# A change to a kernel

A Trainium2 kernel in Tile. Each change is traced through the code before it is run; then its result is given, and at the end why.

## The inputs

From the reference program:

~~~python
D_MODEL = 1024
BATCH = 1
SEQ = 1024
DEPTH = 2
N_META = 16
BLOCK = 128
PAD = BLOCK - N_META
MLA_HEADS = 8
MLA_NOPE = 64
MLA_ROPE = 32
MLA_QK = MLA_NOPE + MLA_ROPE
MLA_V = 64
Q_LORA = 384
KV_LORA = 256
ROPE_BASE = 10000.0
FOX_HEADS = 8
FOX_DIM = 64
CONV_WIDTH = 3
D_FF = 4 * D_MODEL
EPS = 1e-6
NEG = -1e30
N_EVEN = (DEPTH + 1) // 2
N_ODD = DEPTH // 2
ATTN_SPLITS = (Q_LORA, KV_LORA, MLA_ROPE, FOX_HEADS * FOX_DIM, FOX_HEADS * FOX_DIM, FOX_HEADS * FOX_DIM, FOX_HEADS)
ATTN_IN = Q_LORA + KV_LORA + MLA_ROPE + 3 * FOX_HEADS * FOX_DIM + FOX_HEADS
MIX_OUT = MLA_HEADS * MLA_V + FOX_HEADS * FOX_DIM
kernel_name = "hybrid_mla_fox_shortconv_trunk"
_drawn_inputs = setup_inputs
def setup_inputs(seed: int = 0) -> dict:
    key = jax.random.key(seed)
    ks = iter(jax.random.split(key, 32))
    def nrm(shape, scale):
        return jax.random.normal(next(ks), shape, jnp.float32) * scale
    def gain(shape):
        return 1.0 + 0.02 * jax.random.normal(next(ks), shape, jnp.float32)
    out_scale = (2.0 * DEPTH) ** -0.5
    return {
        "x": nrm((BATCH, SEQ, D_MODEL), 1.0),
        "meta_tokens": nrm((N_META, D_MODEL), 1.0),
        "g_mix": gain((DEPTH, D_MODEL)),
        "g_mlp": gain((DEPTH, D_MODEL)),
        "w_in_attn": nrm((N_EVEN, D_MODEL, ATTN_IN), D_MODEL ** -0.5),
        "g_cq": gain((N_EVEN, Q_LORA)),
        "w_uq": nrm((N_EVEN, Q_LORA, MLA_HEADS * MLA_QK), Q_LORA ** -0.5),
        "g_ckv": gain((N_EVEN, KV_LORA)),
        "w_ukv": nrm((N_EVEN, KV_LORA, MLA_HEADS * (MLA_NOPE + MLA_V)), KV_LORA ** -0.5),
        "g_q_mla": gain((N_EVEN, MLA_QK)),
        "g_k_mla": gain((N_EVEN, MLA_QK)),
        "g_q_fox": gain((N_EVEN, FOX_DIM)),
        "g_k_fox": gain((N_EVEN, FOX_DIM)),
        "b_forget": 2.0 + nrm((N_EVEN, FOX_HEADS), 0.1),
        "w_out_attn": nrm((N_EVEN, MIX_OUT, D_MODEL), MIX_OUT ** -0.5 * out_scale),
        "w_in_conv": nrm((N_ODD, D_MODEL, 3 * D_MODEL), D_MODEL ** -0.5),
        "conv_w": nrm((N_ODD, CONV_WIDTH, D_MODEL), CONV_WIDTH ** -0.5),
        "w_out_conv": nrm((N_ODD, D_MODEL, D_MODEL), D_MODEL ** -0.5 * out_scale),
        "w_mlp_up": nrm((DEPTH, D_MODEL, D_FF), D_MODEL ** -0.5),
        "w_mlp_down": nrm((DEPTH, D_FF, D_MODEL), D_FF ** -0.5 * out_scale),
    }
def setup_inputs(seed=0):
    import zlib
    import numpy as np
    out = dict(_drawn_inputs(seed))
    spreads = {}
    factors = {'g_mix': 3.743,
     'g_mlp': 3.4,
     'g_cq': 8.0,
     'g_ckv': 8.0,
     'g_q_mla': 8.0,
     'g_k_mla': 8.0,
     'g_q_fox': 8.0,
     'g_k_fox': 8.0,
     'b_forget': 64.0}
    for name, (base, spread) in spreads.items():
        noise = np.random.default_rng([zlib.crc32(name.encode()), seed]).standard_normal(out[name].shape)
        drawn = base * np.exp(spread * noise) if base else spread * noise
        out[name] = __import__('jax').numpy.asarray(drawn.astype(out[name].dtype))
    for name, factor in factors.items():
        out[name] = (out[name] * factor).astype(out[name].dtype)
    return out
~~~

## The kernel

This version passes the check below. Parts that the changes do not touch are left out, as marked.

~~~python
from contextlib import ExitStack
import numpy as np
import concourse.bass as bass
import concourse.tile as tile
from concourse import mybir
from concourse.masks import make_identity
from concourse._compat import with_exitstack
F32 = mybir.dt.float32
BF16 = mybir.dt.bfloat16
F32R = mybir.dt.float32r
AF = mybir.ActivationFunctionType
ALU = mybir.AluOpType
AX = mybir.AxisListType
PSUM = bass.MemoryType.PSUM
DRAM = bass.MemoryType.DRAM
P = 128
D = 1024
KD = 8
NM = 16
NT = 1040
C0 = 14
NC = NT - C0
NTT = 9
EPS = 1e-6
NEG = -1e30
BIG = 3.0e38
NQL, NKL = 384, 256
DFF = 4096
LAG = 4
TT = [(P * i, P) for i in range(8)] + [(1024, 16)]
def _split(n, most):
    parts = -(-n // most)
    w = -(-n // parts)
    w += w % 2
    return [(a, min(n, a + w)) for a in range(0, n, w)]
@with_exitstack
def trunk(ctx: ExitStack, tc: tile.TileContext, a: dict, out: bass.AP):
    nc = tc.nc
    V, S, G, T = nc.vector, nc.scalar, nc.gpsimd, nc.tensor
    def mm(ps, l, r, first, last):
        T.matmul(ps, lhsT=l, rhs=r, start=first, stop=last)
    def f(t):
        return t.bitcast(F32)
    const = ctx.enter_context(tc.tile_pool(name="const", bufs=1))
    small = ctx.enter_context(tc.tile_pool(name="small", bufs=3))
    S.preload_act_table_set("natural_log_exp_and_others")
    ident = const.tile([P, P], F32, name="ident")
    make_identity(nc, ident)
    ones = const.tile([P, P], F32, name="ones")
    G.memset(ones, 1.0)
    gain = const.tile([P, 4, KD], F32, name="gain")
    nc.sync.dma_start(out=gain, in_=a["gain"])
    def rsqrt(out, var, n, scale, shape, tag, pool=small, eng=None):
        e = eng or V
        v = pool.tile(shape, F32, name="rs" + tag + "v")[:n]
        e.tensor_scalar(out=v, in0=var, scalar1=scale, scalar2=EPS, op0=ALU.mult, op1=ALU.add)
        y = pool.tile(shape, F32, name="rs" + tag + "y")[:n]
        S.activation(out=y, in_=v, func=AF.Ln)
        S.activation(out=y, in_=y, func=AF.Exp, scale=-0.5)
        t = pool.tile(shape, F32, name="rs" + tag + "t")[:n]
        e.tensor_tensor(out=t, in0=y, in1=y, op=ALU.mult)
        e.tensor_tensor(out=t, in0=t, in1=v, op=ALU.mult)
        e.tensor_scalar(out=t, in0=t, scalar1=-0.5, scalar2=1.5, op0=ALU.mult, op1=ALU.add)
        e.tensor_tensor(out=out, in0=y, in1=t, op=ALU.mult)
    with ExitStack() as att:
        ac = att.enter_context(tc.tile_pool(name="ac", bufs=1))
        cs = ac.tile([P, NTT, 32], F32, name="cs")
        nc.scalar.dma_start(out=cs, in_=a["cossin"])
        grope = ac.tile([P, 2, 32], F32, name="grope")
        nc.scalar.dma_start(out=grope, in_=a["g_rope"].partition_broadcast(P))
        bfor = ac.tile([P, 8], F32, name="bfor")
        nc.scalar.dma_start(out=bfor, in_=a["b_forget"].partition_broadcast(P))
        gfox = ac.tile([P, 2, 64], F32, name="gfox")
        nc.scalar.dma_start(out=gfox, in_=a["g_fox"].partition_broadcast(P))
        gmla = ac.tile([P, 2], F32, name="gmla")
        V.memset(gmla, 1.0)
        nc.scalar.dma_start(out=gmla[0:64, :], in_=a["g_nope"])
        gc = ac.tile([P, 5], F32, name="gc")
        nc.scalar.dma_start(out=gc, in_=a["g_c"])
        V.tensor_scalar(out=gfox[:, 0], in0=gfox[:, 0], scalar1=0.125, scalar2=None, op0=ALU.mult)
        tab = []
        for w in range(2):
            tb = ac.tile([P, NTT, 4, 16], F32, name=f"tab{w}")
            g1 = grope[:, w, 0:16].unsqueeze(1).broadcast_to([P, NTT, 16])
            g2 = grope[:, w, 16:32].unsqueeze(1).broadcast_to([P, NTT, 16])
            for n, (x0, g) in enumerate(((0, g1), (0, g2), (16, g2), (16, g1))):
                V.tensor_tensor(out=tb[:, :, n, :], in0=cs[:, :, x0:x0 + 16], in1=g, op=ALU.mult)
            tab.append(tb)
        zmask = ac.tile([P, NT], BF16, name="zmask")
        G.memset(zmask, 0.0)
        G.affine_select(out=zmask[:, 912:], in_=zmask[:, 912:], compare_op=ALU.is_ge, fill=NEG, base=0,
                        pattern=[[-1, P]], channel_multiplier=1)
        identb = ac.tile([P, P], BF16, name="identb")
        V.tensor_copy(out=identb, in_=ident)
        maskb = zmask[:, 912:]
        tri = ac.tile([P, P], F32, name="tri")
        G.memset(tri, 1.0)
        G.affine_select(out=tri, in_=tri, compare_op=ALU.is_ge, fill=0.0, base=0, pattern=[[1, P]], channel_multiplier=-1)
        r = ac.tile([P, NTT], F32, name="r")
        kpe = ac.tile([P, NTT, 32], F32, name="kpe")
        sspe = ac.tile([P, NTT], F32, name="sspe")
        lat = ac.tile([P, 2, NTT], F32, name="lat")
        G.memset(lat, 1.0)
        lf = ac.tile([P, NTT, 8], F32, name="lf")
        G.memset(lf, 0.0)
        G.memset(kpe, 0.0)
        F0 = ac.tile([16, 8], F32, name="F0")
        Fq = ac.tile([P, 8, 8], F32, name="Fq")
        dr = ctx.enter_context(tc.tile_pool(name="dr", bufs=1, space=DRAM))
        frow_d = dr.tile([8, NT], F32, name="frow_d")
        c_d = dr.tile([NT, NQL + NKL], F32, name="c_d")
        mix_d = [dr.tile([P, NC], F32, name=f"mix_d{p}") for p in range(8)]
        with ExitStack() as s1:
            hg = s1.enter_context(tc.tile_pool(name="hg", bufs=1, side="right"))
            pj = s1.enter_context(tc.tile_pool(name="pj", bufs=8, space=PSUM))
            wst = s1.enter_context(tc.tile_pool(name="wst", bufs=4, side="right"))
            wsp = s1.enter_context(tc.tile_pool(name="wsp", bufs=12, side="right"))
            jk = s1.enter_context(tc.tile_pool(name="jk", bufs=2, side="right"))
            def weight(name, N, k):
                raw = wst.tile([P, 512], F32, name="wraw")[:, :N]
                nc.sync.dma_start(out=raw, in_=a[name][:, k, :])
                h = wsp.tile([P, 512], F32R, name="wH")[:, :N]
                l = wsp.tile([P, 512], F32R, name="wL")[:, :N]
                V.tensor_copy(out=h, in_=raw)
                G.tensor_tensor(out=l, in0=raw, in1=f(h), op=ALU.subtract)
                return h, l
            def weights(name, N):
                w = [weight(name, N, k) for k in range(KD)]
                return [x[0] for x in w], [x[1] for x in w]
            xs = ExitStack()
            xp = xs.enter_context(tc.tile_pool(name="xp", bufs=1))
            acc = [xp.tile([P, 9 * P], F32, name=f"acc{n}") for n in range(2)]
# ... lines 133 to 135 left out
            part = [pj.tile([P, 512], F32, name="pp")[:, :296] for i in range(7)]
            for k in range(KD):
                xk = xp.tile([P, NT], F32, name="xk", bufs=4)
                nc.sync.dma_start(out=xk, in_=a["xT"][k])
                W0.append(weight("w_g0", 296, k))
                h = hg.tile([P, NT], F32R, name=f"hgH{k}")
                l = hg.tile([P, NT], F32R, name=f"hgL{k}")
                g = gain[:, 0, k:k + 1]
                S.activation(out=h, in_=xk, func=AF.Copy, scale=g)
                V.scalar_tensor_tensor(out=l, in0=xk, scalar=g, in1=f(h), op0=ALU.mult, op1=ALU.subtract)
                sq = xp.tile([P, NT], F32, name="xsq", bufs=3)
                S.activation(out=sq, in_=xk, func=AF.Square)
                (G, V)[k % 2].tensor_tensor(out=acc[k % 2][:, :NT], in0=acc[k % 2][:, :NT], in1=sq, op=ALU.add)
                H.append(h)
                L.append(l)
                for i in range(7):
                    for n, (x, w) in enumerate(((h, W0[k][0]), (h, W0[k][1]), (l, W0[k][0]))):
                        mm(part[i], x[:, P * i:P * i + P], w, k == 0 and n == 0, k == KD - 1 and n == 2)
            pss = pj.tile([P, 512], F32, name="pp")
            V.tensor_tensor(out=acc[0], in0=acc[0], in1=acc[1], op=ALU.add)
            for i in range(NTT):
                mm(pss[:, i:i + 1], acc[0][:, P * i:P * i + P], ones[:, 0:1], True, True)
            rsqrt(r, pss[:, 0:NTT], P, 1.0 / D, [P, NTT], "r")
            xs.close()
            r2 = small.tile([P, NTT], F32, name="r2", bufs=1)
            V.tensor_tensor(out=r2, in0=r, in1=r, op=ALU.mult)
            fox = ExitStack()
            ft = fox.enter_context(tc.tile_pool(name="ft", bufs=1))
            fqk = [ft.tile([P, NTT, 8, 64], F32, name=f"f{n}") for n in "qk"]
            fv = ft.tile([P, NTT, 512], F32, name="fv")
            for t in fqk:
                G.memset(t[:, 8], 0.0)
            def project(i, WH, WL, N):
                t0, m = TT[i]
                ps = pj.tile([P, 512], F32, name="pp")[:m, :N]
                n = 0
                for k in range(KD):
                    for x, w in ((H, WH), (H, WL), (L, WH)):
                        mm(ps, x[k][:, t0:t0 + m], w[k], n == 0, n == 23)
                        n += 1
                return ps
            def latent(ps, i, m, n, c0, which):
                j = jk.tile([P, 512], F32, name="jk")[:m, :n]
                S.activation(out=j, in_=ps, func=AF.Square, accum_out=lat[:m, which, i:i + 1])
                j = jk.tile([P, 512], F32, name="cr")[:m, :n]
                V.tensor_copy(out=j, in_=ps)
                nc.sync.dma_start(out=c_d[TT[i][0]:TT[i][0] + m, c0:c0 + n], in_=j)
            W = [x[0] for x in W0], [x[1] for x in W0]
            for i, (t0, m) in enumerate(TT):
                ps = part[i] if i < 7 else project(i, *W, 296)
                latent(ps[:, 0:NKL], i, m, NKL, NQL, 1)
                V.tensor_scalar(out=kpe[:m, i, :], in0=ps[:, 256:288], scalar1=r[:m, i:i + 1], scalar2=None, op0=ALU.mult)
                V.scalar_tensor_tensor(out=lf[:m, i, :], in0=ps[:, 288:296], scalar=r[:m, i:i + 1], in1=bfor[:m],
                                       op0=ALU.mult, op1=ALU.add)
            fp = jk
            sh = [P, NTT, 8]
            az = fp.tile(sh, F32, name="az", bufs=1)
            V.tensor_scalar(out=az, in0=lf, scalar1=-1.0, scalar2=None, op0=ALU.mult)
            V.tensor_tensor(out=az, in0=az, in1=lf, op=ALU.max)
            V.tensor_scalar(out=lf, in0=lf, scalar1=0.0, scalar2=None, op0=ALU.min)
            S.activation(out=az, in_=az, func=AF.Exp, scale=-1.0)
            den = fp.tile(sh, F32, name="den", bufs=1)
# ... lines 198 to 200 left out
            s2 = fp.tile(sh, F32, name="s2", bufs=1)
# ... lines 202 to 208 left out
            j = fp.tile([P, NTT, 32], F32, name="pesq", bufs=1)
            V.tensor_tensor(out=j, in0=kpe, in1=kpe, op=ALU.mult)
            V.tensor_reduce(out=sspe, in_=j, axis=AX.X, op=ALU.add)
            kro = fp.tile([P, NTT, 32], F32, name="kro", bufs=1)
# ... lines 213 to 218 left out
            frow = fp.tile([8, NT], F32, name="frow", bufs=1)
            pre = fp.tile([P, NTT, 8], F32, name="pre", bufs=1)
# ... lines 221 to 223 left out
            pq = pj.tile([P, 512], F32, name="pp")
            for i0, i1 in ((0, 4), (4, 8), (8, 9)):
                ps = pj.tile([P, 512], F32, name="pp")
# ... lines 227 to 240 left out
            W = weights("w_g1", NQL)
# ... lines 242 to 248 left out
            for w in range(2):
                W = weights(f"w_g{2 + w}", 512)
                for i, (t0, m) in enumerate(TT):
                    ps = project(i, *W, 512)
                    j = jk.tile([P, 512], F32, name="jk")[:m]
                    S.activation(out=j, in_=ps, func=AF.Square)
                    ss = small.tile([P, 8], F32, name="fss")[:m]
                    V.tensor_reduce(out=ss, in_=j.rearrange("p (h d) -> p h d", d=64), axis=AX.X, op=ALU.add)
                    V.tensor_scalar(out=ss, in0=ss, scalar1=r2[:m, i:i + 1], scalar2=None, op0=ALU.mult)
                    rr = small.tile([P, 8], F32, name="frr")[:m]
# ... lines 259 to 264 left out
            W = weights("w_g4", 512)
# ... lines 266 to 268 left out
        psum = att.enter_context(tc.tile_pool(name="psA", bufs=1, space=PSUM))
        NS = 6
        Sb = []
        scount = [0]
        def open_core(st, side):
            nonlocal awork, S0
            awork = st.enter_context(tc.tile_pool(name="awork", bufs=1, side=side, reuse_waits="tile"))
            Sb[:] = [awork.tile([P, 9 * P], F32, name=f"Sb{n}") for n in range(NS)]
            for s in Sb:
                G.memset(s, 0.0)
            S0 = awork.tile([16, 8, 16], F32, name="S0")
        awork = S0 = None
        def head_T(src, dst_h, dst_l, rows, g):
            for i0, i1 in ((0, 4), (4, 8), (8, 9)):
                ps = psum.tile([P, 512], F32, name="tr", bufs=4)
# ... lines 284 to 293 left out
        def attention(row0, prep, passes, v, bias, fq, scale):
            pts = {}
            def softmax(h, j):
# ... lines 297 to 301 left out
                mx = small.tile([P, 4], F32, name="mx", bufs=6)
                n = 0
                for c0, c1 in _split(nk, 512):
                    ps = psum.tile([P, 512], F32, name="sc", bufs=3)
# ... lines 306 to 317 left out
                nm = small.tile([P, 1], F32, name="nm", bufs=6)
# ... lines 319 to 324 left out
                ls = small.tile([P, 1], F32, name="ls", bufs=6)
# ... lines 326 to 329 left out
            def transposes(h, j, sb):
# ... lines 331 to 333 left out
                if j == base + 1:
                    pts[h] = [[awork.tile([P, 3, 256], F32, name="pt", bufs=12) for _ in range(-(-(hv[1] + 1) // 3))]
                              for hv in halves]
                pt, jj = pts[h][x], halves[x].index(j)
                for b0 in range(0, j + 1, 3):
                    b1 = min(j + 1, b0 + 3)
                    ps = psum.tile([P, 512], F32, name="tr", bufs=4)
# ... lines 341 to 350 left out
            def values(h, halves, pt):
                av = psum.tile([P, 512], F32, name="av", bufs=1)
# ... lines 353 to 360 left out
                o = awork.tile([P, 256], F32, name="mixo", bufs=3)
# ... lines 362 to 382 left out
        def first_scores(h, passes, bias0, scale):
            ps = psum.tile([P, 512], F32, name="sc", bufs=3)
            pp = passes(h)
            for x, (Q, K) in enumerate(pp):
                mm(ps[:, :256], Q[:, 0:P], K[:, 0:256], x == 0, x == len(pp) - 1)
            V.scalar_tensor_tensor(out=S0[:, h, :], in0=ps[0:16, 0:16], scalar=scale, in1=bias0, op0=ALU.mult, op1=ALU.add)
        def first_attend(p0, v):
            mx0 = small.tile([16, 8], F32, name="mx0", bufs=1)
# ... lines 391 to 396 left out
            ps = psum.tile([P, 512], F32, name="tr", bufs=4)
            for h in range(8):
                T.transpose(ps[0:16, 16 * h:16 * h + 16], S0[:, h, :], ident[:16, :16])
            pt0 = awork.tile([16, 8, 16], F32, name="pt0")
            V.tensor_copy(out=pt0.rearrange("p a b -> p (a b)"), in_=ps[0:16, 0:128])
            av = psum.tile([P, 512], F32, name="av", bufs=1)
# ... lines 403 to 405 left out
            o = awork.tile([P, 8], F32, name="mix0", bufs=1)
# ... lines 407 to 409 left out
        with ExitStack() as s2x:
            open_core(s2x, "right")
            fw = s2x.enter_context(tc.tile_pool(name="fw", bufs=1, side="right", reuse_waits="tile"))
            bias0 = fw.tile([16, 8, 16], F32, name="bias0")
            nfs = []
            fh = {}
            def fox_passes(h):
                Q, K1, K2 = fh[h][:3]
                return [(Q, K1), (Q, K2)]
            def fox_bias(h, j, c0, c1):
                return fh[h][3][:, c0:c1]
            def fox_v(h, i, rows):
                return fv[:rows, i, 64 * h:64 * h + 64]
            def fox_prep(h):
                nf = fw.tile([P, NT], F32, name="nf", bufs=3)
                nc.scalar.dma_start(out=nf, in_=frow_d[h].partition_broadcast(P))
                Q = fw.tile([P, NT], F32R, name="fQ", bufs=3)
                K1 = fw.tile([P, NT], F32R, name="fK1", bufs=3)
                K2 = fw.tile([P, NT], F32R, name="fK2", bufs=3)
                for w, dst in ((1, K1), (0, Q)):
                    hl = fw.tile([P, NTT, P], F32R, name="hl", bufs=2)
                    x = fqk[w][:, :, h, :]
                    S.copy(out=hl[:, :, 0:64], in_=x)
                    G.tensor_tensor(out=hl[:, :, 64:128], in0=x, in1=f(hl)[:, :, 0:64], op=ALU.subtract)
                    for i0, i1 in ((0, 4), (4, 8), (8, 9)):
                        ps = psum.tile([P, 512], F32, name="tr", bufs=4)
# ... lines 436 to 439 left out
                        if i0 == 4:
                            V.tensor_copy(out=dst[:, P * i0:P * i0 + n], in_=ps[:, :n])
                        else:
                            S.copy(out=dst[:, P * i0:P * i0 + n], in_=ps[:, :n])
                        yield
                    if w:
                        nc.gpsimd.dma_start(out=K2[0:64], in_=K1[64:128])
                        nc.gpsimd.dma_start(out=K2[64:128], in_=K1[0:64])
                fh[h] = (Q, K1, K2, nf)
                V.tensor_tensor(out=bias0[:, h, :], in0=nf[0:16, 0:16], in1=zmask[0:16, 912:928], op=ALU.add)
                V.tensor_scalar(out=bias0[:, h, :], in0=bias0[:, h, :], scalar1=F0[:, h:h + 1], scalar2=None, op0=ALU.add)
                first_scores(h, fox_passes, bias0[:, h, :], 1.0)
            attention(512, fox_prep, fox_passes, fox_v, fox_bias, lambda h, j: Fq[:, j - 1, h:h + 1], 1.0)
            first_attend(4, fox_v)
        fox.close()
        with ExitStack() as s3:
            cts = ExitStack()
            cT = cts.enter_context(tc.tile_pool(name="cT", bufs=1, reuse_waits="tile"))
            cn = cT.tile([P, NTT, NQL + NKL], F32, name="cn")
            for i, (t0, m) in enumerate(TT):
                nc.sync.dma_start(out=cn[:m, i, :], in_=c_d[t0:t0 + m])
                for w, c in ((0, slice(0, NQL)), (1, slice(NQL, NQL + NKL))):
                    G.tensor_scalar(out=cn[:m, i, c], in0=cn[:m, i, c], scalar1=lat[:m, w, i:i + 1], scalar2=1.0,
                                    op0=ALU.mult, op1=ALU.mult)
            cH = [cT.tile([P, NT], F32R, name=f"cH{k}") for k in range(5)]
            cL = [cT.tile([P, NT], F32R, name=f"cL{k}") for k in range(5)]
# ... lines 466 to 468 left out
            mt = s3.enter_context(tc.tile_pool(name="mt", bufs=1, side="right", reuse_waits="tile"))
            mw = cts.enter_context(tc.tile_pool(name="mw", bufs=1, reuse_waits="tile"))
            qn = mt.tile([P, NTT, 8, 96], F32, name="qn")
            kn = mt.tile([P, NTT, 8, 96], F32, name="kn")
            vm = mt.tile([P, NTT, 512], F32, name="vm")
            hq = {}
            MS = 96.0 ** -0.5
            def mla_passes(h):
                qH, qL, kH, kL = hq[h]
                return [(qH, kH), (qH, kL), (qL, kH)]
            def mla_bias(h, j, c0, c1):
                o = 912 - (NM + P * (j - 1))
                return zmask[:, o + c0:o + c1]
            def mla_v(h, i, rows):
                return vm[:rows, i, 64 * h:64 * h + 64]
            for quad in range(2):
                hs = slice(4 * quad, 4 * quad + 4)
                wts = []
                for nm_, K, N in (("w_uq", 3, NQL), ("w_ukv", 2, 512)):
                    raw = mw.tile([P, 1536], F32, name="mraw", bufs=1)[:, :K * N].rearrange("p (k n) -> p k n", n=N)
                    nc.sync.dma_start(out=raw, in_=a[nm_][quad])
                    h_ = mw.tile([P, K, N], F32R, name=nm_ + "H")
                    l_ = mw.tile([P, K, N], F32R, name=nm_ + "L")
                    S.copy(out=h_, in_=raw)
                    G.tensor_tensor(out=l_, in0=raw, in1=f(h_), op=ALU.subtract)
                    wts.append((h_, l_))
                for i, (t0, m) in enumerate(TT):
                    for which, (k0, K, N) in enumerate(((0, 3, NQL), (3, 2, 512))):
                        WH, WL = wts[which]
                        ps = psum.tile([P, 512], F32, name=("sc", "tr")[which], bufs=(3, 4)[which])[:m, :N]
                        n = 0
                        for k in range(K):
                            for x, w in ((cH, WH), (cH, WL), (cL, WH)):
                                mm(ps, x[k0 + k][:, t0:t0 + m], w[:, k, :], n == 0, n == 3 * K - 1)
                                n += 1
                        d = 96 if which == 0 else 64
                        j = mw.tile([P, NQL], F32, name="mjk", bufs=2)[:m, :4 * d]
                        S.activation(out=j, in_=ps[:, :4 * d], func=AF.Square)
                        ss = small.tile([P, 4], F32, name="mss")[:m]
                        V.tensor_reduce(out=ss, in_=j.rearrange("p (h d) -> p h d", d=d), axis=AX.X, op=ALU.add)
                        if which:
                            V.tensor_scalar(out=ss, in0=ss, scalar1=sspe[:m, i:i + 1], scalar2=None, op0=ALU.add)
                        rr = small.tile([P, 4], F32, name="mrr")[:m]
                        rsqrt(rr, ss, m, 1.0 / 96, [P, 4], "m")
                        if which == 0:
                            V.tensor_tensor(out=qn[:m, i, hs], in0=ps.rearrange("p (h d) -> p h d", d=96),
                                            in1=rr.unsqueeze(2).broadcast_to([m, 4, 96]), op=ALU.mult)
                        else:
                            V.tensor_tensor(out=kn[:m, i, hs, 0:64], in0=ps[:, 0:256].rearrange("p (h d) -> p h d", d=64),
                                            in1=rr.unsqueeze(2).broadcast_to([m, 4, 64]), op=ALU.mult)
                            G.tensor_tensor(out=kn[:m, i, hs, 64:96], in0=kpe[:m, i, :].unsqueeze(1).broadcast_to([m, 4, 32]),
                                            in1=rr.unsqueeze(2).broadcast_to([m, 4, 32]), op=ALU.mult)
                            S.copy(out=vm[:m, i, 256 * quad:256 * quad + 256], in_=ps[:, 256:512])
                    x1, x2 = qn[:m, i, hs, 64:80], qn[:m, i, hs, 80:96]
                    tb = [tab[0][:m, i, n, :].unsqueeze(1).broadcast_to([m, 4, 16]) for n in range(4)]
                    t1 = small.tile([P, 4, 16], F32, name="t1")[:m]
                    t2 = small.tile([P, 4, 16], F32, name="t2")[:m]
# ... lines 526 to 528 left out
                    G.tensor_tensor(out=x2, in0=x2, in1=tb[1], op=ALU.mult)
                    G.tensor_tensor(out=x1, in0=x1, in1=t1, op=ALU.subtract)
                    G.tensor_tensor(out=x2, in0=x2, in1=t2, op=ALU.add)
            cts.close()
            open_core(s3, "left")
            mh = s3.enter_context(tc.tile_pool(name="mh", bufs=1, reuse_waits="tile"))
            def mla_prep(h):
                ops = []
                for w, src in enumerate((qn, kn)):
                    h_ = mh.tile([P, NT], F32R, name=f"m{w}H", bufs=3)
                    l_ = mh.tile([P, NT], F32R, name=f"m{w}L", bufs=3)
                    yield from head_T(lambda i, s=src, h=h: s[:TT[i][1], i, h, :], h_, l_, 96, gmla[:, w:w + 1])
                    ops += [h_[:96], l_[:96]]
                hq[h] = ops
                first_scores(h, mla_passes, zmask[0:16, 912:928], MS)
            attention(0, mla_prep, mla_passes, mla_v, mla_bias, None, MS)
            first_attend(0, mla_v)
    res = ctx.enter_context(tc.tile_pool(name="res", bufs=1, reuse_waits="tile"))
    wp = ctx.enter_context(tc.tile_pool(name="wp", bufs=5, side="right", reuse_waits="tile"))
    mp = ctx.enter_context(tc.tile_pool(name="mp", bufs=8, space=PSUM))
    hT = [res.tile([P, NC], F32, name=f"hT{k}") for k in range(KD)]
    ALL = [(0, 342), (342, 684), (684, 1026)]
    REAL = [(2, 514), (514, 1026)]
    FOUR = [(2, 258), (258, 514), (514, 770), (770, 1026)]
    def wload(src):
        raw = wp.tile([P, KD, P], F32, name="raw", bufs=3)
        nc.sync.dma_start(out=raw, in_=src.rearrange("p (a b) -> p a b", b=P))
        h = wp.tile([P, KD, P], F32R, name="wH")
        l = wp.tile([P, KD, P], F32R, name="wL")
        V.tensor_copy(out=h, in_=raw)
        G.tensor_tensor(out=l, in0=raw, in1=f(h), op=ALU.subtract)
        return h, l
    def down(acts, wts, chunks, last=None, pool=None):
        def one(m, c0, c1):
            ps = mp.tile([P, 512], F32, name="mp")[:, :c1 - c0]
            n, most = 0, 3 * len(acts)
            for (xH, xL), (wH, wL) in zip(acts, wts):
                for x, w in ((xH, wH), (xL, wH), (xH, wL)):
                    mm(ps, w[:, m, :], x[:, c0:c1], n == 0, n == most - 1)
                    n += 1
            V.tensor_tensor(out=hT[m][:, c0:c1], in0=hT[m][:, c0:c1], in1=ps, op=ALU.add)
        if last is None:
            for m in range(KD):
                for c in chunks:
                    one(m, *c)
        else:
            for c in chunks:
                for m in range(KD):
                    one(m, *c)
                    last(pool, m, *c)
    sums = res.tile([P, NC], F32, name="sums")
    def square(pool, m, c0, c1):
        if m == 0:
            S.activation(out=sums[:, c0:c1], in_=hT[m][:, c0:c1], func=AF.Square)
        else:
            sq = pool.tile([P, 342], F32, name="sq", bufs=2)[:, :c1 - c0]
            S.activation(out=sq, in_=hT[m][:, c0:c1], func=AF.Square)
            (V if m >= 6 else G).tensor_tensor(out=sums[:, c0:c1], in0=sums[:, c0:c1], in1=sq, op=ALU.add)
    with ExitStack() as s4:
        ap_ = s4.enter_context(tc.tile_pool(name="mixs", bufs=3))
        for c in range(4):
            acts, wts = [], []
            for p in ((2 * c + 4) % 8, (2 * c + 5) % 8):
                mx_ = ap_.tile([P, NC], F32, name="mixr")
                nc.sync.dma_start(out=mx_, in_=mix_d[p])
                h = ap_.tile([P, NC], F32R, name="aH")
                l = ap_.tile([P, NC], F32R, name="aL")
                S.copy(out=h, in_=mx_)
                G.tensor_tensor(out=l, in0=mx_, in1=f(h), op=ALU.subtract)
                acts.append((h, l))
                wts.append(wload(a["w_out_attn"][p]))
            if c == 0:
                for k in range(KD):
                    nc.sync.dma_start(out=hT[k], in_=a["xT"][k][:, C0:])
            down(acts, wts, ALL, square if c == 3 else None, ap_)
    if "h0" in a:
        for p in range(8):
            nc.sync.dma_start(out=a["h0"][p], in_=hT[p])
    def norm(pool, gi, chunks):
        H = [pool.tile([P, NC], F32R, name=f"nH{k}") for k in range(KD)]
        L = [pool.tile([P, NC], F32R, name=f"nL{k}") for k in range(KD)]
        with tc.tile_pool(name="nrm", bufs=2) as np_:
            for c0, c1 in chunks:
                w = c1 - c0
                ps = mp.tile([P, 512], F32, name="mp")[:, :w]
                mm(ps, ones, sums[:, c0:c1], True, True)
                R = np_.tile([P, 512], F32, name="R")[:, :w]
                rsqrt(R, ps, P, 1.0 / D, [P, w], "n", np_)
                for k in range(KD):
                    t = np_.tile([P, 512], F32, name="nrmt", bufs=3)[:, :w]
                    V.scalar_tensor_tensor(out=t, in0=hT[k][:, c0:c1], scalar=gain[:, gi, k:k + 1], in1=R,
                                           op0=ALU.mult, op1=ALU.mult)
                    S.copy(out=H[k][:, c0:c1], in_=t)
                    (G, V)[k % 2].tensor_tensor(out=L[k][:, c0:c1], in0=t, in1=f(H[k])[:, c0:c1], op=ALU.subtract)
        return H, L
    def up(H, L, w, c0, c1):
        ps = mp.tile([P, 512], F32, name="mp")[:, :c1 - c0]
        n = 0
        for k in range(KD):
            for x, y in ((H, w[0]), (L, w[0]), (H, w[1])):
                mm(ps, y[:, k, :], x[k][:, c0:c1], n == 0, n == 23)
                n += 1
        return ps
    def layer(gi, nchunks, dchunks, lchunks, count, act, rows, last):
        with ExitStack() as st:
            hn = st.enter_context(tc.tile_pool(name="hn", bufs=1))
            H, L = norm(hn, gi, nchunks)
            pool = st.enter_context(tc.tile_pool(name="act", bufs=4))
            tmp = st.enter_context(tc.tile_pool(name="atmp", bufs=2))
            pend = None
            for c in range(count // 2 + 1):
                cur = []
                if c < count // 2:
                    cur.append(act(H, L, pool, tmp, 2 * c))
                if pend is not None:
                    wts = [wload(rows[2 * c - 2]), wload(rows[2 * c - 1])]
                    if c < count // 2:
                        down(pend, wts, dchunks)
                    else:
                        down(pend, wts, lchunks, last, tmp)
                if c < count // 2:
                    cur.append(act(H, L, pool, tmp, 2 * c + 1))
                pend = cur
    def mlp(i, chunks, nchunks, lchunks, last):
        def act(H, L, pool, tmp, m):
            w = wload(a[f"w_up{i}"][m])
            aH = pool.tile([P, NC], F32R, name="aH")
            aL = pool.tile([P, NC], F32R, name="aL")
            for c0, c1 in chunks:
                ps = up(H, L, w, c0, c1)
                t = tmp.tile([P, 512], F32, name="rl", bufs=3)[:, :c1 - c0]
                S.activation(out=t, in_=ps, func=AF.Relu)
                q = tmp.tile([P, 512], F32, name="q", bufs=3)[:, :c1 - c0]
                V.tensor_tensor(out=q, in0=t, in1=t, op=ALU.mult)
                S.copy(out=aH[:, c0:c1], in_=q)
                G.tensor_tensor(out=aL[:, c0:c1], in0=q, in1=f(aH)[:, c0:c1], op=ALU.subtract)
            return aH, aL
        layer(2 * i + 1, nchunks, chunks, lchunks, DFF // P, act, a[f"w_down{i}"], last)
    mlp(0, ALL, ALL, ALL, square)
    if "h1" in a:
        for p in range(8):
            nc.sync.dma_start(out=a["h1"][p], in_=hT[p])
    cw = const.tile([P, KD, 3], F32, name="cw")
    nc.scalar.dma_start(out=cw, in_=a["conv_w"])
    def conv(H, L, pool, tmp, m):
        aH = pool.tile([P, NC], F32R, name="aH")
        aL = pool.tile([P, NC], F32R, name="aL")
        g = tmp.tile([P, NC], F32, name="cg", bufs=1)
        b = tmp.tile([P, NC], F32, name="cb", bufs=1)
# ... lines 678 to 680 left out
        for c0, c1 in ALL:
            t = tmp.tile([P, 342], F32, name="ct")
            S.copy(out=t, in_=up(H, L, wc, c0, c1))
            V.tensor_tensor(out=g[:, c0:c1], in0=t, in1=up(H, L, wu, c0, c1), op=ALU.mult)
            S.copy(out=b[:, c0:c1], in_=up(H, L, wb, c0, c1))
        for c0, c1 in REAL:
            y = tmp.tile([P, 512], F32, name="cy")
            V.tensor_scalar(out=y, in0=g[:, c0:c1], scalar1=cw[:, m, 2:3], scalar2=None, op0=ALU.mult)
            for d in (1, 2):
                V.scalar_tensor_tensor(out=y, in0=g[:, c0 - d:c1 - d], scalar=cw[:, m, 2 - d:3 - d], in1=y,
                                       op0=ALU.mult, op1=ALU.add)
            V.tensor_tensor(out=y, in0=y, in1=b[:, c0:c1], op=ALU.mult)
            S.copy(out=aH[:, c0:c1], in_=y)
            G.tensor_tensor(out=aL[:, c0:c1], in0=y, in1=f(aH)[:, c0:c1], op=ALU.subtract)
        return aH, aL
    layer(2, ALL, REAL, FOUR, KD, conv, a["w_out_conv"], square)
    if "h2" in a:
        for p in range(8):
            nc.sync.dma_start(out=a["h2"][p], in_=hT[p])
    def store(_, m, c0, c1):
        nc.scalar.dma_start(out=out[m, :, c0 - 2:c1 - 2], in_=hT[m][:, c0:c1])
    mlp(1, REAL, FOUR, FOUR, store)
def layouts(x, meta_tokens, g_mix, g_mlp, w_in_attn, g_cq, w_uq, g_ckv, w_ukv, g_q_mla, g_k_mla, g_q_fox, g_k_fox,
            b_forget, w_out_attn, w_in_conv, conv_w, w_out_conv, w_mlp_up, w_mlp_down):
    def blocks(w):
        return w.reshape(-1, P, w.shape[1]).transpose(1, 0, 2)
    def tiles(w):
        return w.reshape(KD, P, -1, P).transpose(2, 1, 0, 3).reshape(-1, P, D)
    r = {"xT": np.concatenate([meta_tokens, x[0]], 0).T.reshape(KD, P, NT)}
    gains = np.stack([g_mix[0], g_mlp[0], g_mix[1], g_mlp[1]])
    r["gain"] = gains.reshape(4, KD, P).transpose(2, 0, 1)
    pos = np.arange(9 * P, dtype=np.float32)
    inv = np.float32(10000.0) ** (-np.arange(0, 32, 2, dtype=np.float32) / np.float32(32))
    ang = (pos[:, None] * inv[None, :]).astype(np.float32)
    r["cossin"] = np.concatenate([np.cos(ang), np.sin(ang)], 1).astype(np.float32).reshape(9, P, 32).transpose(1, 0, 2)
    r["g_rope"] = np.stack([g_q_mla[0, 64:], g_k_mla[0, 64:]])
    r["g_nope"] = np.stack([g_q_mla[0, :64], g_k_mla[0, :64]], 1)
    r["g_fox"] = np.stack([g_q_fox[0], g_k_fox[0]])
    r["g_c"] = np.concatenate([g_cq[0], g_ckv[0]]).reshape(5, P).T
    r["b_forget"] = b_forget[0]
    w = w_in_attn[0]
    r["w_g0"] = blocks(np.concatenate([w[:, 384:672], w[:, 2208:2216]], 1))
    r["w_g1"] = blocks(w[:, :384])
    for n in range(3):
        r[f"w_g{2 + n}"] = blocks(w[:, 672 + 512 * n:1184 + 512 * n])
    r["w_uq"] = w_uq[0].reshape(3, P, 2, 384).transpose(2, 1, 0, 3)
    kv = w_ukv[0].reshape(2, P, 2, 4, 2, 64).transpose(2, 1, 0, 4, 3, 5)
    r["w_ukv"] = kv.reshape(2, P, 2, 512)
    r["w_out_attn"] = w_out_attn[0].reshape(KD, P, D)
    r["w_in_conv"] = tiles(w_in_conv[0])
    r["conv_w"] = conv_w[0].reshape(3, KD, P).transpose(2, 1, 0)
    r["w_out_conv"] = w_out_conv[0].reshape(KD, P, D)
    for i in range(2):
        r[f"w_up{i}"] = tiles(w_mlp_up[i])
        r[f"w_down{i}"] = w_mlp_down[i].reshape(-1, P, D)
    return {n: np.ascontiguousarray(v) for n, v in r.items()}
def kernel(**inputs):
    import concourse.bacc as bacc
    from concourse.bass_utils import run_bass_kernel_spmd
    arrays = layouts(**{n: np.asarray(v) for n, v in inputs.items()})
    nc = bacc.Bacc("TRN2", target_bir_lowering=False, num_devices=1)
    aps = {n: nc.dram_tensor(n, v.shape, mybir.dt.from_np(v.dtype), kind="ExternalInput").ap() for n, v in arrays.items()}
    out = nc.dram_tensor("out_0_dram", (KD, P, 1024), F32, kind="ExternalOutput").ap()
    with tile.TileContext(nc) as tc:
        trunk(tc, aps, out)
    r = run_bass_kernel_spmd(nc, [arrays], core_ids=[0])
    return np.ascontiguousarray(np.asarray(r.results[0]["out_0_dram"]).reshape(D, 1024).T)[None]
~~~

## The check

Each version is built for the chip and then run in the instruction-level simulator with its race detector on. The run must end, and the outputs must be finite and agree with the reference within bounds. A version can fail by a data race, a semaphore race, a deadlock, NaN or inf, wrong values, a read of memory that it has not written, or a refusal by the build. The simulator fills memory that was never written with NaN and refuses most reads of bytes that still belong to an earlier tile. Tile gives a tile its slot at its first write; tiles of one tag take their slots in the order in which the code first writes them, while other ready work may be reordered; a deadlock over slots is found when the kernel is built.

## Change 1, to the kernel above

~~~diff
--- before.py
+++ after.py
@@ -50,14 +50,17 @@
     G.memset(ones, 1.0)
     gain = const.tile([P, 4, KD], F32, name="gain")
     nc.sync.dma_start(out=gain, in_=a["gain"])
-    def rsqrt(out, var, n, scale, shape, tag, pool=small, eng=None):
-        e = eng or V
+    def rsqrt(out, var, n, scale, shape, tag, pool=small, w=None):
+        e = V
         v = pool.tile(shape, F32, name="rs" + tag + "v")[:n]
+        v = v if w is None else v[:, :w]
         e.tensor_scalar(out=v, in0=var, scalar1=scale, scalar2=EPS, op0=ALU.mult, op1=ALU.add)
         y = pool.tile(shape, F32, name="rs" + tag + "y")[:n]
+        y = y if w is None else y[:, :w]
         S.activation(out=y, in_=v, func=AF.Ln)
         S.activation(out=y, in_=y, func=AF.Exp, scale=-0.5)
         t = pool.tile(shape, F32, name="rs" + tag + "t")[:n]
+        t = t if w is None else t[:, :w]
         e.tensor_tensor(out=t, in0=y, in1=y, op=ALU.mult)
         e.tensor_tensor(out=t, in0=t, in1=v, op=ALU.mult)
         e.tensor_scalar(out=t, in0=t, scalar1=-0.5, scalar2=1.5, op0=ALU.mult, op1=ALU.add)
@@ -546,19 +549,20 @@
     res = ctx.enter_context(tc.tile_pool(name="res", bufs=1, reuse_waits="tile"))
     wp = ctx.enter_context(tc.tile_pool(name="wp", bufs=5, side="right", reuse_waits="tile"))
     mp = ctx.enter_context(tc.tile_pool(name="mp", bufs=8, space=PSUM))
+    hn = ctx.enter_context(tc.tile_pool(name="hn", bufs=1, reuse_waits="tile"))
     hT = [res.tile([P, NC], F32, name=f"hT{k}") for k in range(KD)]
     ALL = [(0, 342), (342, 684), (684, 1026)]
     REAL = [(2, 514), (514, 1026)]
     FOUR = [(2, 258), (258, 514), (514, 770), (770, 1026)]
     def wload(src):
-        raw = wp.tile([P, KD, P], F32, name="raw", bufs=3)
+        raw = wp.tile([P, KD, P], F32, name="raw", bufs=2)
         nc.sync.dma_start(out=raw, in_=src.rearrange("p (a b) -> p a b", b=P))
         h = wp.tile([P, KD, P], F32R, name="wH")
         l = wp.tile([P, KD, P], F32R, name="wL")
         V.tensor_copy(out=h, in_=raw)
         G.tensor_tensor(out=l, in0=raw, in1=f(h), op=ALU.subtract)
         return h, l
-    def down(acts, wts, chunks, last=None, pool=None):
+    def down(acts, wts, chunks, last=None, pool=None, norm=None):
         def one(m, c0, c1):
             ps = mp.tile([P, 512], F32, name="mp")[:, :c1 - c0]
             n, most = 0, 3 * len(acts)
@@ -572,18 +576,41 @@
                 for c in chunks:
                     one(m, *c)
         else:
-            for c in chunks:
+            for n, c in enumerate(chunks):
                 for m in range(KD):
                     one(m, *c)
                     last(pool, m, *c)
-    sums = res.tile([P, NC], F32, name="sums")
+                    if norm is not None and n > 0 and m == 3:
+                        norm(*chunks[n - 1])
+            if norm is not None:
+                norm(*chunks[-1])
+    HL = []
+    def norm(gi):
+        H = [hn.tile([P, NC], F32R, name=f"nH{k}") for k in range(KD)]
+        L = [hn.tile([P, NC], F32R, name=f"nL{k}") for k in range(KD)]
+        HL[:] = [H, L]
+        def chunk(c0, c1):
+            w = c1 - c0
+            ps = mp.tile([P, 512], F32, name="mp")[:, :w]
+            mm(ps, ones, sums.pop(c0), True, True)
+            R = hn.tile([P, 342], F32, name="R")[:, :w]
+            rsqrt(R, ps, P, 1.0 / D, [P, 342], "n", hn, w)
+            for k in range(KD):
+                t = hn.tile([P, 342], F32, name="nrmt", bufs=2)[:, :w]
+                V.scalar_tensor_tensor(out=t, in0=hT[k][:, c0:c1], scalar=gain[:, gi, k:k + 1], in1=R,
+                                       op0=ALU.mult, op1=ALU.mult)
+                S.copy(out=H[k][:, c0:c1], in_=t)
+                (G, V)[k % 2].tensor_tensor(out=L[k][:, c0:c1], in0=t, in1=f(H[k])[:, c0:c1], op=ALU.subtract)
+        return chunk
+    sums = {}
     def square(pool, m, c0, c1):
         if m == 0:
-            S.activation(out=sums[:, c0:c1], in_=hT[m][:, c0:c1], func=AF.Square)
+            sums[c0] = hn.tile([P, 342], F32, name="sums", bufs=2)[:, :c1 - c0]
+            S.activation(out=sums[c0], in_=hT[m][:, c0:c1], func=AF.Square)
         else:
-            sq = pool.tile([P, 342], F32, name="sq", bufs=2)[:, :c1 - c0]
+            sq = pool.tile([P, 512], F32, name="q")[:, :c1 - c0]
             S.activation(out=sq, in_=hT[m][:, c0:c1], func=AF.Square)
-            (V if m >= 6 else G).tensor_tensor(out=sums[:, c0:c1], in0=sums[:, c0:c1], in1=sq, op=ALU.add)
+            (G, V)[m % 2].tensor_tensor(out=sums[c0], in0=sums[c0], in1=sq, op=ALU.add)
     with ExitStack() as s4:
         ap_ = s4.enter_context(tc.tile_pool(name="mixs", bufs=3))
         for c in range(4):
@@ -600,27 +627,10 @@
             if c == 0:
                 for k in range(KD):
                     nc.sync.dma_start(out=hT[k], in_=a["xT"][k][:, C0:])
-            down(acts, wts, ALL, square if c == 3 else None, ap_)
+            down(acts, wts, ALL, square if c == 3 else None, ap_, norm(1) if c == 3 else None)
     if "h0" in a:
         for p in range(8):
             nc.sync.dma_start(out=a["h0"][p], in_=hT[p])
-    def norm(pool, gi, chunks):
-        H = [pool.tile([P, NC], F32R, name=f"nH{k}") for k in range(KD)]
-        L = [pool.tile([P, NC], F32R, name=f"nL{k}") for k in range(KD)]
-        with tc.tile_pool(name="nrm", bufs=2) as np_:
-            for c0, c1 in chunks:
-                w = c1 - c0
-                ps = mp.tile([P, 512], F32, name="mp")[:, :w]
-                mm(ps, ones, sums[:, c0:c1], True, True)
-                R = np_.tile([P, 512], F32, name="R")[:, :w]
-                rsqrt(R, ps, P, 1.0 / D, [P, w], "n", np_)
-                for k in range(KD):
-                    t = np_.tile([P, 512], F32, name="nrmt", bufs=3)[:, :w]
-                    V.scalar_tensor_tensor(out=t, in0=hT[k][:, c0:c1], scalar=gain[:, gi, k:k + 1], in1=R,
-                                           op0=ALU.mult, op1=ALU.mult)
-                    S.copy(out=H[k][:, c0:c1], in_=t)
-                    (G, V)[k % 2].tensor_tensor(out=L[k][:, c0:c1], in0=t, in1=f(H[k])[:, c0:c1], op=ALU.subtract)
-        return H, L
     def up(H, L, w, c0, c1):
         ps = mp.tile([P, 512], F32, name="mp")[:, :c1 - c0]
         n = 0
@@ -629,12 +639,11 @@
                 mm(ps, y[:, k, :], x[k][:, c0:c1], n == 0, n == 23)
                 n += 1
         return ps
-    def layer(gi, nchunks, dchunks, lchunks, count, act, rows, last):
+    def layer(gi, dchunks, lchunks, count, act, rows, last):
+        H, L = HL
         with ExitStack() as st:
-            hn = st.enter_context(tc.tile_pool(name="hn", bufs=1))
-            H, L = norm(hn, gi, nchunks)
             pool = st.enter_context(tc.tile_pool(name="act", bufs=4))
-            tmp = st.enter_context(tc.tile_pool(name="atmp", bufs=2))
+            tmp = st.enter_context(tc.tile_pool(name="atmp", bufs=4 if gi % 2 else 2))
             pend = None
             for c in range(count // 2 + 1):
                 cur = []
@@ -645,26 +654,25 @@
                     if c < count // 2:
                         down(pend, wts, dchunks)
                     else:
-                        down(pend, wts, lchunks, last, tmp)
+                        down(pend, wts, lchunks, last, tmp, norm(gi + 1) if gi < 3 else None)
                 if c < count // 2:
                     cur.append(act(H, L, pool, tmp, 2 * c + 1))
                 pend = cur
-    def mlp(i, chunks, nchunks, lchunks, last):
+    def mlp(i, chunks, lchunks, last):
         def act(H, L, pool, tmp, m):
             w = wload(a[f"w_up{i}"][m])
             aH = pool.tile([P, NC], F32R, name="aH")
             aL = pool.tile([P, NC], F32R, name="aL")
             for c0, c1 in chunks:
                 ps = up(H, L, w, c0, c1)
-                t = tmp.tile([P, 512], F32, name="rl", bufs=3)[:, :c1 - c0]
-                S.activation(out=t, in_=ps, func=AF.Relu)
-                q = tmp.tile([P, 512], F32, name="q", bufs=3)[:, :c1 - c0]
-                V.tensor_tensor(out=q, in0=t, in1=t, op=ALU.mult)
+                q = tmp.tile([P, 512], F32, name="q")[:, :c1 - c0]
+                S.activation(out=q, in_=ps, func=AF.Relu)
+                V.tensor_tensor(out=q, in0=q, in1=q, op=ALU.mult)
                 S.copy(out=aH[:, c0:c1], in_=q)
                 G.tensor_tensor(out=aL[:, c0:c1], in0=q, in1=f(aH)[:, c0:c1], op=ALU.subtract)
             return aH, aL
-        layer(2 * i + 1, nchunks, chunks, lchunks, DFF // P, act, a[f"w_down{i}"], last)
-    mlp(0, ALL, ALL, ALL, square)
+        layer(2 * i + 1, chunks, lchunks, DFF // P, act, a[f"w_down{i}"], last)
+    mlp(0, ALL, ALL, square)
     if "h1" in a:
         for p in range(8):
             nc.sync.dma_start(out=a["h1"][p], in_=hT[p])
@@ -684,7 +692,7 @@
             V.tensor_tensor(out=g[:, c0:c1], in0=t, in1=up(H, L, wu, c0, c1), op=ALU.mult)
             S.copy(out=b[:, c0:c1], in_=up(H, L, wb, c0, c1))
         for c0, c1 in REAL:
-            y = tmp.tile([P, 512], F32, name="cy")
+            y = tmp.tile([P, 512], F32, name="q")
             V.tensor_scalar(out=y, in0=g[:, c0:c1], scalar1=cw[:, m, 2:3], scalar2=None, op0=ALU.mult)
             for d in (1, 2):
                 V.scalar_tensor_tensor(out=y, in0=g[:, c0 - d:c1 - d], scalar=cw[:, m, 2 - d:3 - d], in1=y,
@@ -693,13 +701,13 @@
             S.copy(out=aH[:, c0:c1], in_=y)
             G.tensor_tensor(out=aL[:, c0:c1], in0=y, in1=f(aH)[:, c0:c1], op=ALU.subtract)
         return aH, aL
-    layer(2, ALL, REAL, FOUR, KD, conv, a["w_out_conv"], square)
+    layer(2, REAL, FOUR, KD, conv, a["w_out_conv"], square)
     if "h2" in a:
         for p in range(8):
             nc.sync.dma_start(out=a["h2"][p], in_=hT[p])
     def store(_, m, c0, c1):
         nc.scalar.dma_start(out=out[m, :, c0 - 2:c1 - 2], in_=hT[m][:, c0:c1])
-    mlp(1, REAL, FOUR, FOUR, store)
+    mlp(1, REAL, FOUR, store)
 def layouts(x, meta_tokens, g_mix, g_mlp, w_in_attn, g_cq, w_uq, g_ckv, w_ukv, g_q_mla, g_k_mla, g_q_fox, g_k_fox,
             b_forget, w_out_attn, w_in_conv, conv_w, w_out_conv, w_mlp_up, w_mlp_down):
     def blocks(w):
~~~

### Trace

**Step 1. Hunks in order.**
- `rsqrt`: `eng` is replaced by `w`. The engine is always `V`, and the v, y, t tiles may be narrowed to `[:, :w]`.
- New pool `hn` (bufs=1, left, `reuse_waits="tile"`) is opened after `mp`. Tag `raw` goes from 3 slots to 2.
- `down` gains `norm` and calls it at `m == 3` of the next chunk and after the last chunk.
- `norm(gi)` becomes a closure factory that fills `HL`. Tiles nH*, nL*, R, rsnv/y/t and nrmt (2) live in `hn`.
- `sums` becomes a dict of [P, 342] tiles, tag `sums`, 2 slots. `square` borrows tag `q` and alternates G and V.
- s4 passes `norm(1)`. The old `norm` goes.
- `layer` loses `nchunks`, reads `HL`, sizes `atmp` 4 or 2, and passes `norm(gi + 1)`.
- `mlp` merges `rl` into `q`. `conv` renames `cy` to `q`. The calls of `layer` and `mlp` are adjusted.

**Step 2. Do the names and argument positions bind?**
`down(acts, wts, ALL, square if c == 3 else None, ap_, norm(1) if c == 3 else None)` fills last, pool and norm in order. Inside `down` the parameter shadows the outer factory and is called with `norm(*chunks[n - 1])`, two integers, matching `chunk(c0, c1)`. The loop variable `n` in `down` is distinct from the local `n` in `one`. `layer(2 * i + 1, chunks, lchunks, DFF // P, act, ...)` and `layer(2, REAL, FOUR, KD, conv, ...)` match the seven parameters. The closure reads `sums` and `HL`, both bound before the first call. `rsqrt(R, ps, P, 1.0 / D, [P, 342], "n", hn, w)` puts `hn` in pool and `w` in w. Every other visible `rsqrt` caller stops at `tag`. Callers in the left-out lines 259 to 264 and 242 to 248 cannot be read, so nothing is concluded from them.

**Step 3. Does each layer get the right H, L and gain?**
`norm(1)` runs at trace time in s4 (c = 3) and sets `HL`; `mlp(0)` has gi = 1 and unpacks it with `H, L = HL` on entry. At the end of that layer `norm(2)` overwrites `HL`, while the local H and L keep the old tiles. Layer 2 then takes gain row 2, and `norm(3)` follows with row 3. The row order `[g_mix[0], g_mlp[0], g_mix[1], g_mlp[1]]` agrees. For gi = 3 the argument is None, and `store` is `last`.

**Step 4. nH/nL have one slot: can the new tiles overwrite the old while in use?**
Take mlp(0): count // 2 = 16, so c runs 0 to 16. The last `act` calls, tiles 30 and 31, are traced at c = 15. At c = 16 only `down(pend, ...)` runs, reading aH and aL. The first write of the new nH0 is `S.copy(out=H[k][:, c0:c1], in_=t)` in the first chunk's norm, after every `up` in program order. Its slot waits for the old tile's readers, and none of those readers depends on the new tile. No cycle appears here.

**Step 5. `sums`, chunk by chunk, ALL.**
n = 0: m = 0 writes `sums[0]` (slot 0); m = 1..7 add. n = 1: m = 0 writes `sums[342]` (slot 1); after m = 3, `norm(0, 342)` pops `sums[0]` and the ones-matmul reads it. n = 2: `sums[684]` needs slot 0, whose last reader was that matmul, already earlier in order. After m = 3, `norm(342, 684)`; after the loop, `norm(684, 1026)`. The dict ends empty. With FOUR, four tiles alternate over two slots in the same way. The m = 0 activation writes the full width `c1 - c0`, so no add or matmul meets unwritten bytes.
The adds alternate between G and V on one tile; Tile's dependency tracking puts semaphores between them. G touches only SBUF operands.

**Step 6. Is hT final where the norm reads it?**
`norm(0, 342)` reads `hT[k][:, 0:342]` for all k. Those columns received their last add in the n = 0 sweep, m = 0..7. The n = 1 sweep writes columns 342 to 684 only. The next layer's adds come later in program order, and the write-after-read is tracked. The value equals the previous whole-layer norm.

**Step 7. Columns and coverage.**
The norm for gi = 3 runs over FOUR and so leaves nH columns 0 and 1 unwritten. `mlp(1, REAL, ...)` reads 2 to 514 and 514 to 1026 only, which two FOUR chunks each cover. Layer 2 needs columns 0 and up for `g[:, c0 - d:c1 - d]`; its norm ran over ALL. Widths 342 and 256 fit R, nrmt and the [P, 342] rsqrt tiles, and each is written to `:w` before it is read to `:w`.

**Step 8. Shared `q`: a slot cycle?**
In `mlp`, q is written by Relu, squared in place by V (`in0=q, in1=q`, same address, an exact overlap), copied to aH, then subtracted. Four slots serve chunks in code order. In the final `down` no `act` remains, so `sq` waits only for finished q users. In conv two slots serve y and later sq; y never waits on sq of its own layer. In s4 `q` is a new tag with 3 slots of 2048 bytes. An in-place fp32 `tensor_tensor` does not take a two-port mode, since the Trainium skill, on VectorE perf modes, gives it no 2x_2P program; element order is kept.

**Step 9. Engine order across the interleaved norm.**
PE at n = 1: matmuls for m = 0..3, then ones x `sums[0]`, then m = 4. The ones-matmul needs the n = 0, m = 7 add, which needs the V add of hT[7] from a PE group issued earlier. V's later norm operations need that matmul. `mp` has 8 slots; the norm's ps is released when rsqrt's first V operation reads it. Each edge points backward in program order. R and the rs tiles have one slot, reused by the next chunk after their readers. PSUM sees a V read in its own bank, so two engines do not share a bank unordered: live tiles sit in separate banks.

**Step 10. SBUF space, since `hn` now outlives everything after attention.**
Conv layer, raw bytes, before: hT 32832, sums 4104, wp 53248, hn 65664, act 32832, atmp 8208 (cg, cb) + 2736 (ct) + 4096 (cy) + 2736 (sq) = 17776; total 206456.
After: hT 32832, wp 49152, hn 65664 + 8 x 1368 (R, three rs, two nrmt, two sums) = 76608, act 32832, atmp 8208 + 2736 + 4096 = 15040; total 206464. The growth is 8 bytes. With tiles rounded to 32 bytes it is 207328 before and 207360 after, 32 bytes more.
`const` adds 1248. Against about 208 KiB, the padded sum leaves about 4,200 for `small`. The visible `small` tags come to: rsr 576, r2 64, fss and frr 192, mx, nm and ls 576, mx0 32, mss, mrr and rsm 480, t1 and t2 1536, in all 3456. The hidden tags cannot be totalled, but `small` itself does not change. The former version fitted 32 bytes lower, so only a margin under 32 bytes would refuse this one.
s4: 33024 + 49152 + 77056 + 9 x 4128 + 6144 = 202528, below the conv layer. mlp: 33024 + 49152 + 77056 + 33024 + 8192 = 200448, lower still.

**Step 11. `raw` with 2 slots.**
Each `raw` is read by V (h) and by G (l) and is then free; the third DMA waits for the first pair. wH and wL keep 5 slots, exactly conv's three plus two rows. The raw release needs its wH and wL slots, which older matmuls free. No back edge arises.

**Step 12. Forecast.**
No fault was found in order, slots, coverage or values. The riskiest new access is the one-slot nH rewritten inside the final `down`. It is closed by `if c < count // 2:` guarding both `act` calls, so no reader of the old tile is left after it. The remaining doubts are the thin SBUF margin and any hidden `rsqrt` call with `eng`. The forecast is a pass.

Verdict before the run: it passes the check (chance of passing: 84 in 100).

### Result

The version passed the check.

## Why change 1 passed

A near version was refused by the build:

~~~text
AssertionError: scalar_tensor_tensor: in0 and in1 cannot both be in PSUM; an instruction reads at most one non-scalar input from PSUM (copy one to SBUF first)
  line 674, in trunk: mlp(0, ALL, ALL, square)
  line 673, in mlp: layer(2 * i + 1, chunks, lchunks, DFF // P, act, a[f"w_down{i}"], last)
  line 651, in layer: cur.append(act(H, L, pool, tmp, 2 * c))
  line 669, in act: V.scalar_tensor_tensor(out=q, in0=ps, scalar=0.0, in1=ps, op0=ALU.max, op1=ALU.mult)
~~~

From that version to this one:

~~~diff
--- before.py
+++ after.py
@@ -667,5 +667,6 @@
                 ps = up(H, L, w, c0, c1)
                 q = tmp.tile([P, 512], F32, name="q")[:, :c1 - c0]
-                V.scalar_tensor_tensor(out=q, in0=ps, scalar=0.0, in1=ps, op0=ALU.max, op1=ALU.mult)
+                S.activation(out=q, in_=ps, func=AF.Relu)
+                V.tensor_tensor(out=q, in0=q, in1=q, op=ALU.mult)
                 S.copy(out=aH[:, c0:c1], in_=q)
                 G.tensor_tensor(out=aL[:, c0:c1], in0=q, in1=f(aH)[:, c0:c1], op=ALU.subtract)
~~~

The place closest to breaking is the start of the `mlp` activation, where the change drops the `rl` tile and squares in place. The matmul result `ps` lies in PSUM. `S.activation(out=q, in_=ps, func=AF.Relu)` moves it to SBUF with one PSUM input, and `V.tensor_tensor(out=q, in0=q, in1=q, op=ALU.mult)` then reads only the SBUF tile `q`, input and output at the same addresses.

The near version fused the two into `V.scalar_tensor_tensor(out=q, in0=ps, scalar=0.0, in1=ps, op0=ALU.max, op1=ALU.mult)`. Both tensor inputs were `ps`, and the build stopped with "in0 and in1 cannot both be in PSUM". The rule is in the message, and the Trainium skill's PSUM page has it too: a VectorE instruction may take at most one tensor input from PSUM, and on trn2 a second one is read as zeros with no error. The near version's refusal therefore stands for a real fault; its effect on a chip was not run.

The rest of the rewrite holds because each norm chunk is traced after the `down` sweep that finishes its columns, and because `if c < count // 2:` keeps every reader of the old `nH`/`nL` ahead of their rewrite.

The trace in hindsight. The forecast was right. Steps 4 to 6 carried it: one-slot `nH`/`nL`, two `sums` slots, and `hT` columns complete before the norm. Step 8 looked at the line where the near version failed, but asked only about overlap and slots; that Relu moves `ps` out of PSUM before the two-input multiply was not said.

Recounted, the conv sums hold: 206456 and 206464 raw, 207328 and 207360 rounded, and 3456 for the printed `small` tags.



The pass settles the two doubts left open: the SBUF margin after 32 more bytes, and a hidden `rsqrt` call with `eng`, which would have stopped the build. Step 10 rested in part on unprinted `small` tags, and Step 2 on unprinted callers.

To carry over. When a change merges or fuses the vector work that follows a matmul, check that each VectorE instruction takes at most one tensor input from PSUM and that the other has been moved to SBUF first.
